# A change to a kernel

A Trainium2 kernel in Tile for eight cores. Each change is traced through the code before it is run; then its result is given, and at the end why.

## The inputs

From the reference program:

~~~python
D_MODEL = 1024
BATCH = 1
SEQ = 512
DEPTH = 1
GRID_W = 64
CTX_LEN = 256
N_HEADS = 8
QK_NOPE_DIM = 64
QK_ROPE_DIM = 32
V_HEAD_DIM = 64
Q_LORA_RANK = 384
KV_LORA_RANK = 256
ROPE_THETA = 10000.0
CONV_DIM = 512
CONV_WIDTH = 3
D_FF = 2816
Q_BLOCK = 128
EPS = 1e-6
ATTN_DIM = N_HEADS * V_HEAD_DIM
KV_END = KV_LORA_RANK
KR_END = KV_END + QK_ROPE_DIM
Q_END = KR_END + Q_LORA_RANK
CX_END = Q_END + CONV_DIM
CB_END = CX_END + CONV_DIM
CC_END = CB_END + CONV_DIM
GA_END = CC_END + D_MODEL
GC_END = GA_END + D_MODEL
IN_COLS = GC_END
kernel_name = 'hybrid_mla_shortconv_convffn_dit_block'
_drawn_inputs = setup_float32
def setup_float32(seed: int = 0) -> dict:
    key = jax.random.key(0)
    ks = jax.random.split(key, 24)
    L, D = DEPTH, D_MODEL
    def nrm(k, shape, fan_in, gain=1.0):
        return jax.random.normal(k, shape, jnp.float32) * (gain * fan_in ** -0.5)
    def norm_gain(k, shape):
        return 1.0 + 0.05 * jax.random.normal(k, shape, jnp.float32)
    def bias(k, shape):
        return 0.02 * jax.random.normal(k, shape, jnp.float32)
    return {
        'x': jax.random.normal(ks[0], (BATCH, SEQ, D), jnp.float32),
        'c': jax.random.normal(ks[1], (BATCH, D), jnp.float32),
        'ctx': jax.random.normal(ks[2], (BATCH, CTX_LEN, D), jnp.float32),
        'c_ctx': jax.random.normal(ks[3], (D,), jnp.float32),
        'w_ada': nrm(ks[4], (L, D, 6 * D), D, 0.5),
        'b_ada': bias(ks[5], (L, 6 * D)),
        'norm1_g': norm_gain(ks[6], (L, D)),
        'w_in': nrm(ks[7], (L, D, IN_COLS), D),
        'q_norm_g': norm_gain(ks[8], (L, Q_LORA_RANK)),
        'kv_norm_g': norm_gain(ks[9], (L, KV_LORA_RANK)),
        'w_uq': nrm(ks[10], (L, Q_LORA_RANK, N_HEADS * (QK_NOPE_DIM + QK_ROPE_DIM)), Q_LORA_RANK),
        'w_ukv': nrm(ks[11], (L, KV_LORA_RANK, N_HEADS * (QK_NOPE_DIM + V_HEAD_DIM)), KV_LORA_RANK),
        'conv_w': nrm(ks[12], (L, CONV_WIDTH, CONV_DIM), CONV_WIDTH),
        'conv_b': bias(ks[13], (L, CONV_DIM)),
        'w_attn_out': nrm(ks[14], (L, ATTN_DIM, D), ATTN_DIM),
        'w_conv_out': nrm(ks[15], (L, CONV_DIM, D), CONV_DIM),
        'w_o': nrm(ks[16], (L, D, D), D),
        'norm2_g': norm_gain(ks[17], (L, D)),
        'w_up': nrm(ks[18], (L, D, 2 * D_FF), D),
        'ffn_conv_w': nrm(ks[19], (L, CONV_WIDTH, 2 * D_FF), CONV_WIDTH),
        'ffn_conv_b': bias(ks[20], (L, 2 * D_FF)),
        'w_down': nrm(ks[21], (L, D_FF, D), D_FF),
        'final_g': norm_gain(ks[22], (D,)),
    }
def setup_float32(seed=0):
    import zlib
    import numpy as np
    out = dict(_drawn_inputs(seed))
    spreads = {}
    factors = {'ctx': 8.0,
     'c_ctx': 4.159,
     'norm1_g': 3.045,
     'q_norm_g': 8.0,
     'kv_norm_g': 8.0,
     'w_uq': 4.16,
     'conv_b': 26.147,
     'norm2_g': 3.579,
     'ffn_conv_b': 8.0}
    for name, (base, spread) in spreads.items():
        noise = np.random.default_rng([zlib.crc32(name.encode()), seed]).standard_normal(out[name].shape)
        drawn = base * np.exp(spread * noise) if base else spread * noise
        out[name] = __import__('jax').numpy.asarray(drawn.astype(out[name].dtype))
    for name, factor in factors.items():
        out[name] = (out[name] * factor).astype(out[name].dtype)
    return out
def setup_inputs():
    return {k: jnp.asarray(v).astype(jnp.bfloat16) for k, v in setup_float32(0).items()}
~~~

## The kernel

This version passes the check below. Lines that stand in the diff are not repeated here, as marked.

~~~python
import contextlib
import numpy as np
import ml_dtypes
from concourse import bass, mybir
AF = mybir.ActivationFunctionType
ALU = mybir.AluOpType
AX = mybir.AxisListType
BF = mybir.dt.bfloat16
F32 = mybir.dt.float32
R8 = ("core_a", "core_b", "hbm")
GROUPS = [list(range(8))]
EPS = 1e-6
def input_shard_spec():
    return {
        "w_ada": (None, R8, None),
        "c": (None, R8),
        "c_ctx": (R8,),
        "ctx": (None, R8, None),
        "conv_w": (None, None, R8),
        "conv_b": (None, R8),
        "w_down": (None, R8, None),
    }
def rope_tables():
    t = np.arange(512)
    inv = 10000.0 ** (-np.arange(0, 16, 2, dtype=np.float64) / 16)
    ang = np.stack([(t // 64)[:, None] * inv, (t % 64)[:, None] * inv], axis=1)
    cos = np.repeat(np.cos(ang)[:, :, None, :], 2, axis=2).reshape(512, 32)
    sin = np.sin(ang)
    sgn = np.stack([-sin, sin], axis=2).reshape(512, 32)
    tab = np.zeros((8, 128, 160))
    for r in range(8):
        own = slice(64 * r, 64 * r + 64)
        tab[r, 0:64, 0:64] = 1.0
        tab[r, 64:96, 0:64] = cos[own].T
        tab[r, 96:128, 0:64] = sgn[own].T
        tab[r, :, 0:64] *= 96 ** -0.5
        tab[r, 0:32, 64:128] = cos[own].T
        tab[r, 32:64, 64:128] = sgn[own].T
        tab[r, 0:32, 128:160] = 1.0
    dup = np.zeros((64, 128))
    for i in range(64):
        dup[i, 64 + i % 32] = 1.0
        dup[i, 96 + i % 32] = 1.0
    return tab.reshape(1024, 160), dup
def kernel(tc, ins, outs):
    nc = tc.nc
    out = outs[0]
    pid = nc.partition_id()
    tab_np, dup_np = rope_tables()
    tab_d = nc.inline_tensor(tab_np.astype(np.float32), name="ropetab")
    dup_d = nc.inline_tensor(dup_np.astype(np.float32), name="krdup")
    id_d = nc.inline_tensor(np.eye(128).astype(ml_dtypes.bfloat16), name="ident")
    V, S, T, G = nc.vector, nc.scalar, nc.tensor, nc.gpsimd
    def after(a, b):
# ... lines 55 to 69 stand in the diff
        def bank(name, dt=F32):
            return pools[0].tile([128, 512 if dt == F32 else 1024], dt, name=name, tag="bank", bufs=pools[1])
        def st(shape, name, dt=BF, **kw):
            return sb.tile(shape, dt, name=name, **kw)
        xr = st([96, 1024], "xr")
        ada = st([128, 6144], "ada", tag="ada")
        ccol = st([128, 2], "ccol")
        ident = st([128, 128], "ident_sb")
        prm = st([80, 128], "prm")
        wmk = st([128, 8, 320], "wmk")
        wmq = st([128, 8, 384], "wmq")
        loc = st([128, 160], "loc", F32)
        dup = st([64, 128], "dup", F32)
        wuq = st([128, 3, 768], "wuq", tag="rcv0")
        wukv = st([128, 2, 1024], "wukv", tag="rcv1")
        wc = st([128, 8, 3, 64], "wc")
        wg = st([128, 8, 2, 128], "wg")
        cw = st([8, 352], "cw")
        cw2 = st([4, 64], "cw2")
        wao = st([128, 4, 1024], "wao")
        wco = st([128, 4, 1024], "wco")
        wo = st([128, 8, 1024], "wo")
        wup = st([128, 8, 704], "wup", tag="fall1")
        wdn = st([128, 3, 1024], "wdn")
        w_in = ins["w_in"][0].rearrange("(k p) f -> p k f", p=128)
        w_up = ins["w_up"][0].rearrange("(k p) f -> p k f", p=128)
        x = ins["x"][0]
        sy = nc.sync.dma_start
        G.dma_start(out=ccol[:, 0:1], in_=ins["c"][:].rearrange("o p -> p o"))
        G.dma_start(out=ccol[:, 1:2], in_=ins["c_ctx"][:].unsqueeze(1))
        sy(out=ada[:, 0:1024], in_=ins["w_ada"][0][:, 0:1024])
        sy(out=xr[0:64], in_=x[bass.ds(pid * 64, 64), :])
        sy(out=xr[64:96], in_=ins["ctx"][0])
        sy(out=ada[:, 1024:2048], in_=ins["w_ada"][0][:, 1024:2048])
        sy(out=ident[:], in_=id_d[:])
        sy(out=prm[0:48], in_=ins["b_ada"].rearrange("o (t f) -> (o t) f", f=128))
        sy(out=prm[48:56], in_=ins["norm1_g"].rearrange("o (t f) -> (o t) f", f=128))
        sy(out=prm[72:75], in_=ins["q_norm_g"].rearrange("o (t f) -> (o t) f", f=128))
        sy(out=prm[75:77], in_=ins["kv_norm_g"].rearrange("o (t f) -> (o t) f", f=128))
# ... lines 109 to 114 stand in the diff
        epst = st([128, 1], "epst", F32)
        zer = st([128, 512], "zer")
        pr = st([64, 514], "pr")
        V.memset(zer[:], 0.0)
        V.memset(ones[:], 1.0)
        V.memset(epst[:], EPS)
        V.memset(pr[:, 0:1], 0.0)
        V.memset(pr[:, 513:514], 0.0)
        wcount = [0]
        def warm(n):
            wcount[0] += 1
            b = bank(f"warm{wcount[0]}")
            for i in range(n):
                T.matmul(b[:], zer[:, 0:128], zer[:], start=True, stop=True)
        warm(9)
        ch = st([128, 2], "ch", F32)
        ce = st([128, 2], "ce", F32)
        scf = st([128, 2], "scf", F32)
        schl = st([128, 2, 2], "schl")
        V.tensor_scalar(ch[:], ccol[:], -1.0, 80.0, ALU.mult, ALU.min)
        S.activation(ce[:], ch[:], AF.Exp)
        table(0, AF.Sqrt)
        V.tensor_scalar(ce[:], ce[:], 1.0, None, ALU.add)
        V.reciprocal(ce[:], ce[:])
# ... lines 139 to 156 stand in the diff
        sy(out=loc[:], in_=tab_d[bass.ds(pid * 128, 128), :])
        sy(out=dup[:], in_=dup_d[:])
        sy(out=wuq[:], in_=ins["w_uq"][0].rearrange("(k p) f -> p k f", p=128))
        sy(out=cw2[0:3], in_=ins["conv_w"][0])
        sy(out=cw2[3:4], in_=ins["conv_b"][:])
        fw = ins["ffn_conv_w"][0]
        fb = ins["ffn_conv_b"]
        for j in range(2):
            sy(out=cw[4 * j:4 * j + 3], in_=fw[:, bass.ds(pid * 352 + 2816 * j, 352)])
            sy(out=cw[4 * j + 3:4 * j + 4], in_=fb[:, bass.ds(pid * 352 + 2816 * j, 352)])
        junk = st([96, 1024], "junk")
        rsx = st([96, 1], "rsx", F32)
        dgh = st([96, 2, 96], "dgh")
        S.activation(junk[:], xr[:], AF.Square, scale=1.0 / 32, accum_out=rsx[:])
        S.activation(rsx[:], rsx[:], AF.Sqrt, bias=epst[0:96])
        V.reciprocal(rsx[:], rsx[:])
        V.tensor_scalar(dgh[:, 0], ident[0:96, 0:96], rsx[:], None, ALU.mult)
        V.scalar_tensor_tensor(dgh[:, 1], ident[0:96, 0:96], rsx[:], dgh[:, 0], ALU.mult, ALU.subtract)
        warm(2)
        xo = bank("xo", BF)
        xoT = st([128, 8, 64], "xoT")
        for k in range(8):
            T.transpose(xo[:, k * 64:(k + 1) * 64], xr[0:64, k * 128:(k + 1) * 128], ident[0:64, 0:64])
        ptx = big("ptx")
        for k in range(8):
            c0 = 512 * (k // 4) + 96 * (k % 4)
            for j in range(2):
                T.matmul(ptx[:, c0:c0 + 96], xr[:, k * 128:(k + 1) * 128], dgh[:, j], start=(j == 0), stop=(j == 1))
        px = [ptx[:, 512 * j:512 * j + 384].rearrange("p (k t) -> p k t", t=96) for j in range(2)]
        xcT = st([128, 8, 32], "xcT", F32)
        for j in range(2):
            S.copy(xcT[:, 4 * j:4 * j + 4], px[j][:, :, 64:96])
        pc = st([128, 80], "pc", F32)
        pt = bank("pt_prm", BF)
# ... lines 191 to 198 stand in the diff
                        pc[:, 0:16].unsqueeze(2).broadcast_to([128, 16, 2]), ALU.add)
        a1 = st([128, 8, 2], "a1", F32)
        V.scalar_tensor_tensor(a1[:], modu[:, 1], 1.0, pc[:, 48:56].unsqueeze(2).broadcast_to([128, 8, 2]), ALU.add, ALU.mult)
        hl = st([128, 8, 96], "hl")
        xnT = st([128, 8, 64], "xnT", F32)
        hct = st([128, 8, 32], "hct", F32)
        for j in range(2):
            sl = slice(4 * j, 4 * j + 4)
            V.tensor_tensor(xnT[:, sl], px[j][:, :, 0:64], a1[:, sl, 0:1].broadcast_to([128, 4, 64]), ALU.mult)
# ... lines 208 to 222 stand in the diff
        for lp, w, c0, m, o0, n in regions:
            for k in range(8):
                T.matmul(lp[0:m, o0:o0 + n], w[:, k, c0:c0 + m], hl[:, k, 0:n], start=(k == 0), stop=(k == 7))
        sqk = st([128, 192], "sqk")
        sqq = st([128, 192], "sqq")
# ... lines 228 to 243 stand in the diff
            T.matmul(sp[:, 0:96], ones[:], sqk[:, 96 * k:96 * k + 96], start=(k == 0), stop=(k == 1))
        for k in range(2):
            T.matmul(sp[0:96, 96:97], sqk[:, 96 * k:96 * k + 96], ones[:, 0:1], start=(k == 0), stop=(k == 1))
        krp = bank("krp")
        T.matmul(krp[:, 0:96], dup[:], krt[:], start=True, stop=True)
        for k in range(3):
            T.matmul(sp2[:, 0:64], ones[:], sqq[:, 64 * k:64 * k + 64], start=(k == 0), stop=(k == 2))
        rsb = st([128, 160], "rsb", F32)
        rst = st([96, 1], "rst", F32)
        krs = st([128, 96], "krs")
        S.activation(rsb[:, 0:96], sp[:, 0:96], AF.Sqrt, bias=epst[:])
        S.activation(rst[:], sp[0:96, 96:97], AF.Sqrt, bias=epst[0:96])
        S.copy(krs[64:128, :], krp[64:128, 0:96])
# ... lines 257 to 269 stand in the diff
        kp = big("kp")
        for h in range(8):
            c0 = 512 * (h // 4) + 96 * (h % 4)
            i = 0
            for cs in (chi, clo):
                for k in range(2):
                    T.matmul(kp[0:64, c0:c0 + 96], wukv[:, k, h * 128:h * 128 + 64], cs[:, 96 * k:96 * k + 96], start=(i == 0), stop=(i == 3))
                    i += 1
        kl = st([64, 8, 96], "kl")
        for j in range(2):
            V.tensor_tensor(kl[:, 4 * j:4 * j + 4, :], kp[0:64, 512 * j:512 * j + 384].rearrange("p (h t) -> p h t", t=96),
                            rsb[0:64, 0:96].unsqueeze(1).broadcast_to([64, 4, 96]), ALU.mult)
        vp = bank("vp")
        for k in range(2):
            T.matmul(vp[0:96, :].rearrange("p (h d) -> p h d", d=64), chi[:, 96 * k:96 * k + 96],
                     wukv[:, k, :].rearrange("p (h d) -> p h d", d=128)[:, :, 64:128], start=(k == 0), stop=(k == 1))
        vl = st([96, 8, 64], "vl")
        S.activation(vl[:].rearrange("p h d -> p (h d)"), vp[0:96, :], AF.Copy, scale=rst[:])
        table(1, AF.Tanh)
        qp = bank("qp")
        for h in range(8):
            i = 0
            for cs in (chi, clo):
                for k in range(3):
                    T.matmul(qp[:, h * 64:h * 64 + 64], wuq2[:, k, h, :], cs[:, 192 + 64 * k:256 + 64 * k], start=(i == 0), stop=(i == 5))
# ... lines 295 to 307 stand in the diff
        wao_d = ins["w_attn_out"][0].rearrange("(k p) f -> p k f", p=128)
        wco_d = ins["w_conv_out"][0].rearrange("(k p) f -> p k f", p=128)
        wo_d = ins["w_o"][0].rearrange("(k p) f -> p k f", p=128)
        def loads(w, d, n):
            for j in range(0, w.shape[1], n):
                chain.append(sy(out=w[:, j:j + n], in_=d[:, j:j + n]))
        loads(wco, wco_d, 1)
        for j in range(2, 6):
            chain.append(sy(out=ada[:, 1024 * j:1024 * j + 1024], in_=ins["w_ada"][0][:, 1024 * j:1024 * j + 1024]))
        loads(wo, wo_d, 1)
        loads(wao, wao_d, 1)
        after(chain[0], dl)
        for i in range(3, len(chain)):
            after(chain[i], chain[i - 3])
        h2 = hall[:].rearrange("p k r t -> p k (r t)")
        sbg = st([64, 512], "sbg")
# ... lines 324 to 331 stand in the diff
                T.matmul(p[0:m, :], w[:, k], h2[:, k, :], start=(k == 0), stop=(k == 7))
            return p
        widths = (128, 128, 96, 128, 128, 96)
        cols = (0, 128, 256, 352, 480, 608)
        pw = bank("pw", BF)
        T.transpose(pw[0:64, 32:36], cw2[:], ident[0:4, 0:4])
        for j in range(3):
# ... lines 339 to 355 stand in the diff
        rsm = st([128, 4], "rsm", F32)
        oT = st([64, 8, 64], "oT")
# ... lines 358 to 365 stand in the diff
            V.reduce_max(nmx[:, t:t + 1], s[:, 0:768], AX.X, negate=True)
            Ps[t] = st([128, 768], "P", tag="P", bufs=3)
            S.activation(Ps[t][:], s[:, 0:768], AF.Exp, bias=nmx[:, t:t + 1], accum_out=sm[:, t:t + 1])
        def xproj(half):
            if half == 0:
                gps["x"] = bank("xp")
            for k in range(4 * half, 4 * half + 4):
                T.matmul(gps["x"][:], wc[:, k, 0:2, :].rearrange("p j f -> p (j f)"), h2[:, k, :], start=(k == 0), stop=(k == 7))
# ... lines 374 to 386 stand in the diff
                gps[j] = bank(f"gp{j}")
            for k in range(4 * half, 4 * half + 4):
                T.matmul(gps[j][:], wg[:, k, j, :], h2[:, k, :], start=(k == 0), stop=(k == 7))
            if half:
                S.activation(gt[:, j, :], gps[j][:], AF.Tanh, scale=0.5)
        def diag(t):
            V.reciprocal(rsm[:, t:t + 1], sm[:, t:t + 1])
# ... lines 394 to 419 stand in the diff
        take(0)
        zmul()
# ... lines 422 to 455 stand in the diff
            chain.append(sy(out=wup[:, :, 352 * j:352 * j + 352], in_=w_up[:, :, bass.ds(pid * 352 + 2816 * j, 352)]))
        chain.append(sy(out=wdn[:, 0:2, :], in_=ins["w_down"][0][0:256].rearrange("(k p) f -> p k f", p=128)))
        chain.append(sy(out=wdn[0:96, 2, :], in_=ins["w_down"][0][256:352]))
        after(chain[0], lo)
# ... lines 460 to 472 stand in the diff
            for k in range(4):
                T.matmul(yc[:, m * 64:m * 64 + 64], wco[:, k, m * 128:(m + 1) * 128], zall[:, 2 * k, :], start=(k == 0), stop=(k == 3))
        t2 = st([128, 8, 64], "t2")
        V.scalar_tensor_tensor(t2[:], g16[:, 8:16], 1.0, yc[:].rearrange("p (m t) -> p m t", t=64), ALU.add, ALU.mult)
        S.copy(paired(oall)[64:128, :, 0], paired(oall)[0:64, :, 1])
        ya = [bank("ya0"), bank("ya1")]
        t1 = st([128, 8, 64], "t1")
        for j in range(2):
            for m in range(4 * j, 4 * j + 4):
                for k in range(4):
                    T.matmul(ya[j][:, (m % 4) * 64:(m % 4) * 64 + 64], wao[:, k, m * 128:(m + 1) * 128], oall[:, 2 * k, :], start=(k == 0), stop=(k == 3))
            sl = slice(4 * j, 4 * j + 4)
# ... lines 485 to 491 stand in the diff
        wp = [bank("wp0"), bank("wp1")]
        for j in range(2):
            for m in range(4 * j, 4 * j + 4):
                for k in range(8):
                    T.matmul(wp[j][:, (m % 4) * 64:(m % 4) * 64 + 64], wo[:, k, m * 128:(m + 1) * 128], t1[:, k, :], start=(k == 0), stop=(k == 7))
            sl = slice(4 * j, 4 * j + 4)
# ... lines 498 to 504 stand in the diff
        warm(12)
        rs2 = st([128, 64], "rs2", F32)
        S.activation(rs2[:], ssp[:, 0:64], AF.Sqrt, bias=epst[:])
# ... lines 508 to 519 stand in the diff
        ups = {}
        def up_part(i, j, kh):
            w, c0 = widths[i], cols[i + 3 * j]
            if kh == 0:
                ups[i, j] = bank(f"up{i}_{j}")
            for k in range(4):
                T.matmul(ups[i, j][0:w, :], wup[:, 4 * kh + k, c0:c0 + w],
                         hfa[kh][:, k].rearrange("p r t -> p (r t)"), start=(kh == 0 and k == 0), stop=(kh == 1 and k == 3))
        upad = st([96, 514], "upad")
# ... lines 529 to 557 stand in the diff
            for k in ks:
                w = widths[k]
                T.matmul(dps[c][:], wdn[0:w, k, c * 128:(c + 1) * 128], act[0:w, k, :], start=(k == 0), stop=(k == 2))
        up_part(0, 1, 0)
# ... lines 562 to 588 stand in the diff
                S.activation(part[:, c, :], dps[c][:], AF.Copy, scale=modl[:, 24 + c:25 + c])
# ... lines 590 to 597 stand in the diff
        nsp = bank("nsp")
        fps = [bank("fp0"), bank("fp1")]
        for hh in range(2):
            for q in (2 * hh, 2 * hh + 1):
                o0 = 128 * (q % 2)
                for r in range(8):
                    T.matmul(fps[hh][:, o0:o0 + 128], ident[:], rv[q][:, r].rearrange("p c t -> p (c t)"), start=(r == 0), stop=(r == 7))
            xs = x2[:, hh * 4:hh * 4 + 4, :]
            V.tensor_tensor(xs.rearrange("p c t -> p (c t)"), fps[hh][:, 0:256], x1T[:, hh * 4:hh * 4 + 4, :].rearrange("p c t -> p (c t)"), ALU.add)
            S.activation(sq2[:, hh * 4:hh * 4 + 4, :], xs, AF.Square, scale=1.0 / 32)
            V.tensor_tensor(x2b[:, hh * 4:hh * 4 + 4, :], xs, pc[:, 64 + hh * 4:68 + hh * 4].unsqueeze(2).broadcast_to([128, 4, 64]), ALU.mult)
        for c in range(8):
            T.matmul(nsp[0:64, 0:1], sq2[:, c, :], ones[:, 0:1], start=(c == 0), stop=(c == 7))
# ... lines 611 to 623 stand in the diff
~~~

## The check

Each version is built for the chip and then run in the instruction-level simulator with its race detector on. The run must end, and the outputs must be finite and agree with the reference within bounds. A version can fail by a data race, a semaphore race, a deadlock, NaN or inf, wrong values, a read of memory that it has not written, or a refusal by the build. The simulator fills memory that was never written with NaN and refuses most reads of bytes that still belong to an earlier tile. Tile gives a tile its slot at its first write; tiles of one tag take their slots in the order in which the code first writes them, while other ready work may be reordered; a deadlock over slots is found when the kernel is built. The race detector takes semaphore waits and drains, with what follows from them, as order. Queue order serves between TensorE's matmuls and transposes, except in the row-tile case below; on another engine it does not order a compute instruction's write after an earlier compute instruction's read, whatever the distance. It also counts as data races, when nothing orders them, two engines on one PSUM bank and 32-partition quadrant, reads included; two matmuls from different row tiles of one tiling mode into one bank and quadrant; and two Pool instructions in which different Q7 cores both read or both write the same 16 partitions, the cores being counted from each operand's start partition. A wait on an engine's compute instruction covers its earlier compute instructions. Most reads of SBUF or PSUM bytes last written under another tensor's name are refused, padding included.

## Change 1, to the kernel above

~~~diff
--- before.py
+++ after.py
@@ -55,15 +55,18 @@
         tc.add_manual_dep(a.ins, b.ins.name,
                           mybir.DependencyInfo(mybir.DependencyClass.Sync, mybir.DependencyReason.DATA),
                           reason="order of issue")
+    state = {"next": 0}
     def exchange(*parts):
-        dsts = [p[0] for p in parts]
-        with tc.collective(replica_groups=GROUPS, shared_outs=dsts, sems=len(parts)) as cc:
-            incs = [cc.remote_dma_broadcast_einops(d, s, remote_sem=cc.sems[i], **{form: pat})
-                    for i, (d, s, form, pat) in enumerate(parts)]
-            for i, d in enumerate(dsts):
-                cc.wait_inc(cc.sems[i], incs[i], acquire=[d])
+        cc, first = state["cc"], state["next"]
+        state["next"] += len(parts)
+        incs = [cc.remote_dma_broadcast_einops(d, s, remote_sem=cc.sems[first + i], **{form: pat})
+                for i, (d, s, form, pat) in enumerate(parts)]
+        def arrive(which=range(len(parts))):
+            for i in which:
+                cc.wait_inc(cc.sems[first + i], incs[i], acquire=[parts[i][0]])
+        return arrive
     with tc.manual_schedule(engines={mybir.EngineType.SP, mybir.EngineType.PE, mybir.EngineType.DVE, mybir.EngineType.Activation, mybir.EngineType.Pool}), tc.sbuf_pool(name="sb", bufs=1) as sb, \
-            contextlib.ExitStack() as stack:
+            contextlib.ExitStack() as stack, contextlib.ExitStack() as links:
         pools = [stack.enter_context(tc.tile_pool(name="ps", bufs=1, space=bass.MemoryType.PSUM)), 4]
         def big(name, rows=128):
             return pools[0].tile([rows, 1024], F32, name=name, tag="big", bufs=2)
@@ -109,6 +112,20 @@
         sy(out=prm[56:64], in_=ins["norm2_g"].rearrange("o (t f) -> (o t) f", f=128))
         sy(out=prm[64:72], in_=ins["final_g"].rearrange("(t f) -> t f", f=128))
         dmy = st([1, 8], "dmy", F32)
+        allp_a = st([128, 8, 32], "allp_a", F32)
+        allp_b = st([128, 8, 32], "allp_b", F32)
+        hall = st([128, 8, 8, 64], "hall", tag="fall0")
+        KT = st([128, 8, 96], "KT")
+        qT = st([128, 8, 64], "qT")
+        vv = st([96, 8, 64], "vv")
+        zall = st([128, 8, 64], "zall")
+        gall = st([128, 8, 2, 64], "gall")
+        oall = st([128, 8, 64], "oall")
+        hfa = [st([128, 4, 8, 64], f"hfa{j}") for j in range(2)]
+        rv = [st([128, 8, 2, 64], f"rcv{q}") for q in range(4)]
+        state["cc"] = links.enter_context(tc.collective(
+            replica_groups=GROUPS, sems=16,
+            shared_outs=[t[:] for t in (allp_a, allp_b, hall, KT, qT, vv, zall, gall, oall, *hfa, *rv)]))
         def table(i, func):
             S.activation(dmy[:, i:i + 1], epst[0:1], func)
         ones = st([128, 128], "ones")
@@ -139,18 +156,17 @@
         V.tensor_tensor(scf[:], ce[:], ccol[:], ALU.mult)
         V.tensor_copy(schl[:, 0], scf[:])
         V.tensor_tensor(schl[:, 1], scf[:], schl[:, 0], ALU.subtract)
-        def mod_part(name, t0, n, nv):
+        def mod_part(name, t0, n, nv, allp):
             mp = bank("mp_" + name)
             for t in range(n):
                 for j in range(nv):
                     T.matmul(mp[:, nv * t:nv * t + nv], ada[:, (t0 + t) * 128:(t0 + t + 1) * 128], schl[:, j, 0:nv], start=(j == 0), stop=(j == nv - 1))
             part = st([128, nv * n], "part_" + name, F32)
-            allp = st([128, 8, nv * n], "allp_" + name, F32)
             red = st([128, n, nv], "red_" + name, F32)
             trig = V.tensor_copy(part[:], mp[:, 0:nv * n])
-            exchange((allp[:], part[:], "repeat", "R p f -> S p R f"))
-            return lambda: V.tensor_reduce(red[:].rearrange("p t v -> p (t v)"), allp[:].rearrange("p r f -> p f r"), AX.X, ALU.add), red, trig
-        reduce_a, red, mod_a = mod_part("a", 0, 16, 2)
+            arrive = exchange((allp[:], part[:], "repeat", "R p f -> S p R f"))
+            return arrive, lambda: V.tensor_reduce(red[:].rearrange("p t v -> p (t v)"), allp[:].rearrange("p r f -> p f r"), AX.X, ALU.add), red, trig
+        arrive_a, reduce_a, red, mod_a = mod_part("a", 0, 16, 2, allp_a)
         after(sy(out=wmk[:, :, 0:288], in_=w_in[:, :, 0:288]), mod_a)
         sy(out=wmq[:], in_=w_in[:, :, 288:672])
         sy(out=wukv[:], in_=ins["w_ukv"][0].rearrange("(k p) f -> p k f", p=128))
@@ -191,8 +207,9 @@
         T.transpose(pt[:, 0:77], prm[0:77, :], ident[0:77, 0:77])
         V.tensor_copy(pc[:, 0:77], pt[:, 0:77])
         for h in range(2):
-            G.tensor_copy(wmk[:, :, 288:320].rearrange("p k (a h j) -> p k a h j", a=2, h=2)[:, :, :, h],
-                          wmk[:, :, 256:288].rearrange("p k (a h j) -> p k a h j", a=2, h=2)[:, :, :, 1 - h])
+            S.copy(wmk[:, :, 288:320].rearrange("p k (a h j) -> p k a h j", a=2, h=2)[:, :, :, h],
+                   wmk[:, :, 256:288].rearrange("p k (a h j) -> p k a h j", a=2, h=2)[:, :, :, 1 - h])
+        arrive_a()
         reduce_a()
         modu = st([128, 2, 8, 2], "modu", F32)
         V.tensor_tensor(modu[:].rearrange("p c t v -> p (c t) v"), red[:],
@@ -208,15 +225,14 @@
             G.tensor_tensor(hct[:, sl], xcT[:, sl], a1[:, sl, 1:2].broadcast_to([128, 4, 32]), ALU.mult)
             mh = V.tensor_tensor(hl[:, sl, 0:64], xnT[:, sl], modu[:, 0, sl, 0:1].broadcast_to([128, 4, 64]), ALU.add)
             G.tensor_tensor(hl[:, sl, 64:96], hct[:, sl], modu[:, 0, sl, 1:2].broadcast_to([128, 4, 32]), ALU.add)
-        hall = st([128, 8, 8, 64], "hall", tag="fall0")
-        exchange((hall[:], hl[:, :, 0:64], "repeat", "R p k t -> S p k R t"))
+        hall_in = exchange((hall[:], hl[:, :, 0:64], "repeat", "R p k t -> S p k R t"))
         V.tensor_copy(xoT[:].rearrange("p k t -> p (k t)"), xo[:, 0:512])
         for j in range(3):
             l = sy(out=wc[:, :, j, :], in_=w_in[:, :, bass.ds(pid * 64 + 672 + 512 * j, 64)])
             if j == 0:
                 after(l, mh)
         sy(out=wg[:], in_=w_in[:, :, bass.ds(pid * 256 + 2208, 256)].rearrange("p k (c f) -> p k c f", c=2))
-        warm(3)
+        warm(7)
         lk, lq = bank("lk"), bank("lq")
         regions = [(lk, wmk, 0, 128, 0, 96), (lk, wmk, 128, 128, 96, 96), (lk, wmk, 256, 64, 192, 96),
                    (lq, wmq, 0, 128, 0, 64), (lq, wmq, 128, 128, 64, 64), (lq, wmq, 256, 128, 128, 64)]
@@ -228,16 +244,18 @@
         krt = st([64, 96], "krt", F32)
         chi = st([128, 384], "chi")
         clo = st([128, 384], "clo")
-        def hilo(lp, i0, n, g, o0):
+        groups = [(lk, 0, 96, 75, 0), (lk, 96, 96, 76, 96), (lq, 0, 64, 72, 192), (lq, 64, 64, 73, 256), (lq, 128, 64, 74, 320)]
+        def lows(which):
+            for lp, i0, n, g, o0 in which:
+                V.scalar_tensor_tensor(clo[:, o0:o0 + n], lp[:, i0:i0 + n], pc[:, g:g + 1], chi[:, o0:o0 + n], ALU.mult, ALU.subtract)
+        S.activation(sqk[:], lk[:, 0:192], AF.Square, scale=1.0 / 16)
+        for lp, i0, n, g, o0 in groups[:2]:
             V.tensor_scalar(chi[:, o0:o0 + n], lp[:, i0:i0 + n], pc[:, g:g + 1], None, ALU.mult)
-            V.scalar_tensor_tensor(clo[:, o0:o0 + n], lp[:, i0:i0 + n], pc[:, g:g + 1], chi[:, o0:o0 + n], ALU.mult, ALU.subtract)
-        S.activation(sqk[:], lk[:, 0:192], AF.Square, scale=1.0 / 16)
+        lows(groups[:2])
         V.tensor_tensor(krt[:], lk[0:64, 192:288], loc[0:64, 64:160], ALU.mult)
-        hilo(lk, 0, 96, 75, 0)
-        hilo(lk, 96, 96, 76, 96)
         S.activation(sqq[:], lq[:, 0:192], AF.Square, scale=384 ** -0.5)
-        for k in range(3):
-            hilo(lq, 64 * k, 64, 72 + k, 192 + 64 * k)
+        for lp, i0, n, g, o0 in groups[2:]:
+            S.activation(chi[:, o0:o0 + n], lp[:, i0:i0 + n], AF.Copy, scale=pc[:, g:g + 1])
         sp = bank("sp")
         sp2 = bank("sp2")
         for k in range(2):
@@ -257,13 +275,14 @@
         S.activation(rsb[:, 96:160], sp2[:, 0:64], AF.Sqrt, bias=epst[:])
         V.reciprocal(rst[:], rst[:])
         V.reciprocal(rsb[:, 0:96], rsb[:, 0:96])
+        lows(groups[2:])
         tq = st([128, 64], "tq", F32)
         V.reciprocal(rsb[:, 96:160], rsb[:, 96:160])
         V.tensor_tensor(tq[:], loc[:, 0:64], rsb[:, 96:160], ALU.mult)
         wuq2 = st([128, 3, 8, 128], "wuq2")
         wq4 = wuq[:].rearrange("p k (n d) -> p k n d", d=96)
         for k in range(3):
-            (V.tensor_copy if k == 1 else S.copy)(wuq2[:, k, :, 0:96], wq4[:, k])
+            (G.tensor_copy if k == 2 else V.tensor_copy)(wuq2[:, k, :, 0:96], wq4[:, k])
             for h in range(2):
                 G.tensor_copy(wuq2[:, k, :, 96:128].rearrange("p n (a h j) -> p n a h j", a=2, h=2)[:, :, :, h],
                               wq4[:, k, :, 64:96].rearrange("p n (a h j) -> p n a h j", a=2, h=2)[:, :, :, 1 - h])
@@ -295,13 +314,15 @@
                     i += 1
         ql = st([128, 8, 64], "ql")
         mq = V.tensor_tensor(ql[:], qp[:].rearrange("p (h t) -> p h t", t=64), tq[:].unsqueeze(1).broadcast_to([128, 8, 64]), ALU.mult)
-        KT = st([128, 8, 96], "KT")
-        qT = st([128, 8, 64], "qT")
-        vv = st([96, 8, 64], "vv")
-        exchange((KT[0:64], kl[:], "rearrange", "R p S t -> S p R t"),
-                 (KT[64:128], krs[64:128, :], "repeat", "R p t -> S p R t"),
-                 (vv[:], vl[:], "rearrange", "R p S t -> S p R t"),
-                 (qT[:], ql[:], "rearrange", "R p S t -> S p R t"))
+        kv_in = exchange((KT[0:64], kl[:], "rearrange", "R p S t -> S p R t"),
+                         (KT[64:128], krs[64:128, :], "repeat", "R p t -> S p R t"),
+                         (vv[:], vl[:], "rearrange", "R p S t -> S p R t"),
+                         (qT[:], ql[:], "rearrange", "R p S t -> S p R t"))
+        hall_in()
+        kv_in()
+        V2 = st([128, 6, 64], "V2")
+        for a in range(4):
+            G.tensor_copy(V2[32 * a:32 * a + 32, 4:6, :], vv[64:96].rearrange("p (r a) d -> p r a d", a=4)[:, :, a])
         dly = st([128, 512], "dly", F32)
         dl = S.copy(dly[:], ql[:].rearrange("p h t -> p (h t)"))
         chain = []
@@ -324,8 +345,6 @@
         sx = st([64, 512], "sx")
         gt = st([128, 2, 512], "gt")
         zT = st([64, 8, 64], "zT")
-        zall = st([128, 8, 64], "zall")
-        gall = st([128, 8, 2, 64], "gall")
         def proj(name, w, m):
             p = bank(name)
             for k in range(8):
@@ -339,17 +358,16 @@
             T.transpose(pw[0:widths[j], j * 8:j * 8 + 8], cw[:, cols[j]:cols[j] + widths[j]], ident[0:8, 0:8])
         w2c = st([64, 4], "w2c", F32)
         V.tensor_copy(w2c[:], pw[0:64, 32:36])
-        d2 = st([64, 3, 64], "d2")
         fc = st([128, 3, 8], "fc", F32)
         for k in range(3):
-            V.tensor_scalar(d2[:, k, :], ident[0:64, 0:64], w2c[:, k:k + 1], None, ALU.mult)
             V.tensor_copy(fc[0:widths[k], k, :], pw[0:widths[k], k * 8:k * 8 + 8])
         cp = proj("cp", wc[:, :, 2, :], 64)
         S.copy(sx[:], cp[0:64, :])
+        for two in range(2):
+            S.copy(V2[64 * two:64 * two + 64, 0:4, :], vv[0:64].rearrange("p (r two) d -> p r two d", two=2)[:, :, two])
         dtap = st([96, 3, 128], "dtap")
         for k in range(3):
             G.tensor_scalar(dtap[:, k, :], ident[0:96, :], fc[0:96, 2, k:k + 1], None, ALU.mult)
-        K2 = KT[:].rearrange("p r t -> p (r t)")
         Q2 = qT[:].rearrange("p r t -> p (r t)")
         nmx = st([128, 4], "nmx", F32)
         sm = st([128, 4], "sm", F32)
@@ -358,8 +376,9 @@
         Ps, ss, PTs = {}, {}, {}
         def scores(t):
             s = big(f"s{t}")
-            for n0, n1 in ((0, 512), (512, 768)):
-                T.matmul(s[:, n0:n1], Q2[:, t * 128:(t + 1) * 128], K2[:, n0:n1], start=True, stop=True)
+            for n0, k0, n in ((0, 0, 64), (512, 64, 32)):
+                T.matmul(s[:, n0:n0 + 8 * n].rearrange("p (r t) -> p r t", t=n), Q2[:, t * 128:(t + 1) * 128],
+                         KT[:, :, k0:k0 + n], start=True, stop=True)
             ss[t] = s
         def soft(t):
             s = ss[t]
@@ -374,13 +393,15 @@
         def zmul():
             V.tensor_tensor(pr[:, 1:513], gps["x"][0:64, :], sx[:], ALU.mult)
             S.copy(sbg[:], gps["x"][64:128, :])
-        def zconv():
-            gps["z"] = bank("zp")
-            for k in range(3):
-                T.matmul(gps["z"][0:64, :], d2[:, k, :], pr[:, k:k + 512], start=(k == 0), stop=(k == 2))
-        def zout():
-            V.scalar_tensor_tensor(zT[:].rearrange("p s t -> p (s t)"), gps["z"][0:64, :], w2c[:, 3:4], sbg[:], ALU.add, ALU.mult)
-            exchange((zall[0:64], zT[:], "rearrange", "R p S t -> S p R t"))
+        cz = st([64, 512], "cz", F32)
+        def zstep(i):
+            if i == 0:
+                S.activation(cz[:], pr[:, 0:512], AF.Identity, scale=w2c[:, 0:1], bias=w2c[:, 3:4])
+            elif i < 3:
+                V.scalar_tensor_tensor(cz[:], pr[:, i:i + 512], w2c[:, i:i + 1], cz[:], ALU.mult, ALU.add)
+            else:
+                V.tensor_tensor(zT[:].rearrange("p s t -> p (s t)"), cz[:], sbg[:], ALU.mult)
+                return exchange((zall[0:64], zT[:], "rearrange", "R p S t -> S p R t"))
         gps = {}
         def gate(j, half):
             if half == 0:
@@ -394,26 +415,26 @@
             dgs[t] = st([128, 128], "dg", tag="dg", bufs=2)
             V.tensor_scalar(dgs[t][:], ident[:], rsm[:, t:t + 1], None, ALU.mult)
         def flip(t):
-            PTs[t] = st([96, 8, 128], "PT", tag="PT", bufs=2)
+            PTs[t] = st([128, 6, 128], "PT", tag="PT", bufs=2)
             for j in range(2):
                 pjs[t, j] = bank(f"p{j}_{t}")
-                for k in range(4):
-                    T.matmul(pjs[t, j][0:96, k * 128:(k + 1) * 128], Ps[t][:, (4 * j + k) * 96:(4 * j + k + 1) * 96], dgs[t][:], start=True, stop=True)
+                for k in range(4 - 2 * j):
+                    T.matmul(pjs[t, j][:, k * 128:(k + 1) * 128], Ps[t][:, (4 * j + k) * 128:(4 * j + k + 1) * 128], dgs[t][:], start=True, stop=True)
         def take(t):
-            for j in range(2):
-                (S.copy if j else V.tensor_copy)(PTs[t][:, 4 * j:4 * j + 4].rearrange("p k q -> p (k q)"), pjs[t, j][0:96, :])
+            V.tensor_copy(PTs[t][:, 0:4].rearrange("p k q -> p (k q)"), pjs[t, 0][:])
+            S.copy(PTs[t][:, 4:6].rearrange("p k q -> p (k q)"), pjs[t, 1][:, 0:256])
         def values(t):
             ops[t] = bank(f"op{t}")
-            for k in range(8):
-                T.matmul(ops[t][0:64, 0:128], vv[:, k, :], PTs[t][:, k, :], start=(k == 0), stop=(k == 7))
+            for k in range(6):
+                T.matmul(ops[t][0:64, 0:128], V2[:, k, :], PTs[t][:, k, :], start=(k == 0), stop=(k == 5))
         def put(t):
             return V.tensor_copy(oT[:, 2 * t:2 * t + 2].rearrange("p s t -> p (s t)"), ops[t][0:64, 0:128])
         dgs, pjs, ops = {}, {}, {}
+        xproj(0)
         scores(0)
         scores(1)
         soft(0)
         soft(1)
-        xproj(0)
         xproj(1)
         diag(0)
         flip(0)
@@ -422,34 +443,39 @@
         scores(2)
         diag(1)
         gate(0, 0)
+        flip(1)
         values(0)
-        flip(1)
         soft(2)
+        zstep(0)
         take(1)
         put(0)
         scores(3)
-        zconv()
+        zstep(1)
         diag(2)
         gate(0, 1)
+        flip(2)
         values(1)
-        flip(2)
         soft(3)
         take(2)
+        zstep(2)
         put(1)
-        zout()
+        diag(3)
         gate(1, 0)
-        diag(3)
+        flip(3)
         values(2)
-        flip(3)
+        z_in = zstep(3)
         take(3)
+        gate(1, 1)
         put(2)
-        reduce_b, red2, _ = mod_part("b", 16, 32, 1)
-        gate(1, 1)
+        g_in = exchange((gall[:], gt[:], "rearrange", "R p c (S t) -> S p R c t"))
         values(3)
         lo = put(3)
-        oall = st([128, 8, 64], "oall")
-        exchange((oall[0:64], oT[:], "rearrange", "R p S t -> S p R t"),
-                 (gall[:], gt[:], "rearrange", "R p c (S t) -> S p R c t"))
+        z_in()
+        o_in = exchange((oall[0:64], oT[:], "rearrange", "R p S t -> S p R t"))
+        arrive_b, reduce_b, red2, _ = mod_part("b", 16, 32, 1, allp_b)
+        g_in()
+        o_in()
+        arrive_b()
         table(2, AF.Sqrt)
         chain = []
         for j in range(2):
@@ -460,13 +486,9 @@
         def paired(a):
             return a[:].rearrange("p (r two) t -> p r two t", two=2)
         V.tensor_copy(paired(zall)[64:128, :, 0], paired(zall)[0:64, :, 1])
-        reduce_b()
         modl = st([128, 32], "modl", F32)
-        V.tensor_tensor(modl[:], red2[:, :, 0], pc[:, 16:48], ALU.add)
         g1h = st([128, 8], "g1h", F32)
-        V.tensor_scalar(g1h[:], modl[:, 0:8], 0.5, None, ALU.mult)
         a2 = st([128, 8], "a2", F32)
-        V.scalar_tensor_tensor(a2[:], modl[:, 16:24], 1.0, pc[:, 56:64], ALU.add, ALU.mult)
         g16 = gall[:].rearrange("p r c t -> p (r c) t")
         yc = bank("yc")
         for m in range(8):
@@ -485,7 +507,11 @@
             V.scalar_tensor_tensor(t1[:, 4 * j:4 * j + 4], g16[:, 4 * j:4 * j + 4], 1.0,
                                    ya[j][:, 0:256].rearrange("p (m t) -> p m t", t=64), ALU.add, ALU.mult)
             V.tensor_tensor(t1[:, sl], t1[:, sl], t2[:, sl], ALU.add)
-        warm(3)
+        reduce_b()
+        V.tensor_tensor(modl[:], red2[:, :, 0], pc[:, 16:48], ALU.add)
+        V.tensor_scalar(g1h[:], modl[:, 0:8], 0.5, None, ALU.mult)
+        V.scalar_tensor_tensor(a2[:], modl[:, 16:24], 1.0, pc[:, 56:64], ALU.add, ALU.mult)
+        warm(2)
         x1T = st([128, 8, 64], "x1T", F32)
         sq1 = st([128, 8, 64], "sq1")
         xa = st([128, 8, 64], "xa", F32)
@@ -498,7 +524,7 @@
             V.tensor_tensor(x1T[:, sl], wp[j][:, 0:256].rearrange("p (m t) -> p m t", t=64), g1h[:, sl].unsqueeze(2).broadcast_to([128, 4, 64]), ALU.mult)
             V.tensor_tensor(x1T[:, sl], x1T[:, sl], xoT[:, sl], ALU.add)
             S.activation(sq1[:, sl], x1T[:, sl], AF.Square, scale=1.0 / 32)
-            V.tensor_tensor(xa[:, sl], x1T[:, sl], a2[:, sl].unsqueeze(2).broadcast_to([128, 4, 64]), ALU.mult)
+            G.tensor_tensor(xa[:, sl], x1T[:, sl], a2[:, sl].unsqueeze(2).broadcast_to([128, 4, 64]), ALU.mult)
         ssp = bank("ssp")
         for k in range(8):
             T.matmul(ssp[:, 0:64], ones[:], sq1[:, k, :], start=(k == 0), stop=(k == 7))
@@ -508,12 +534,12 @@
         table(4, AF.Silu)
         V.reciprocal(rs2[:], rs2[:])
         hf = st([128, 8, 64], "hf")
-        hfa = [st([128, 4, 8, 64], f"hfa{j}") for j in range(2)]
         for j in range(2):
             sl = slice(4 * j, 4 * j + 4)
             V.tensor_tensor(xa[:, sl], xa[:, sl], rs2[:].unsqueeze(1).broadcast_to([128, 4, 64]), ALU.mult)
             V.tensor_tensor(hf[:, sl], xa[:, sl], modl[:, 8 + 4 * j:12 + 4 * j].unsqueeze(2).broadcast_to([128, 4, 64]), ALU.add)
-        exchange(*[(hfa[j][:], hf[:, 4 * j:4 * j + 4], "repeat", "R p k t -> S p k R t") for j in range(2)])
+        hf_in = exchange(*[(hfa[j][:], hf[:, 4 * j:4 * j + 4], "repeat", "R p k t -> S p k R t") for j in range(2)])
+        hf_in()
         stack.close()
         pools[:] = [stack.enter_context(tc.tile_pool(name="ps2", bufs=1, space=bass.MemoryType.PSUM)), 8]
         act = st([128, 3, 512], "act")
@@ -529,29 +555,36 @@
         V.memset(upad[:, 0:1], 0.0)
         V.memset(upad[:, 513:514], 0.0)
         cvs = {}
-        def conv(i, j):
+        cv = {}
+        def tap(i, j):
             w, f0 = widths[i], 4 * j
-            u = ups[i, j]
-            cv = st([128, 512], "cv", F32, tag="cv", bufs=2)
+            cv[i, j] = st([128, 512], "cv", F32, tag=f"cv{j}", bufs=2)
             cvs[i, j] = st([128, 512], "cvb", tag=f"cvb{j}", bufs=2)
-            S.activation(cv[0:w, :], u[0:w, :], AF.Identity, scale=fc[0:w, i, f0 + 1:f0 + 2], bias=fc[0:w, i, f0 + 3:f0 + 4])
-            V.scalar_tensor_tensor(cv[0:w, 1:512], u[0:w, 0:511], fc[0:w, i, f0:f0 + 1], cv[0:w, 1:512], ALU.mult, ALU.add)
-            V.tensor_copy(cvs[i, j][0:w, 511:512], cv[0:w, 511:512])
-            V.scalar_tensor_tensor(cvs[i, j][0:w, 0:511], u[0:w, 1:512], fc[0:w, i, f0 + 2:f0 + 3], cv[0:w, 0:511], ALU.mult, ALU.add)
-        def finish(i):
+            S.activation(cv[i, j][0:w, :], ups[i, j][0:w, :], AF.Identity, scale=fc[0:w, i, f0 + 1:f0 + 2], bias=fc[0:w, i, f0 + 3:f0 + 4])
+        def left(i, j):
+            w, f0 = widths[i], 4 * j
+            c = cv[i, j]
+            V.scalar_tensor_tensor(c[0:w, 1:512], ups[i, j][0:w, 0:511], fc[0:w, i, f0:f0 + 1], c[0:w, 1:512], ALU.mult, ALU.add)
+            G.tensor_copy(cvs[i, j][0:w, 511:512], c[0:w, 511:512])
+        def right(i, j):
+            w, f0 = widths[i], 4 * j
+            V.scalar_tensor_tensor(cvs[i, j][0:w, 0:511], ups[i, j][0:w, 1:512], fc[0:w, i, f0 + 2:f0 + 3], cv[i, j][0:w, 0:511], ALU.mult, ALU.add)
+        gsx = {}
+        def silu(i):
             w = widths[i]
-            gs = st([128, 512], "gs", tag="gs", bufs=2)
+            gsx[i] = st([128, 512], "gs", tag="gs", bufs=2)
             if i < 2:
-                S.activation(gs[0:w, :], cvs[i, 0][0:w, :], AF.Silu)
+                S.activation(gsx[i][0:w, :], cvs[i, 0][0:w, :], AF.Silu)
             else:
                 gc = bank("gc")
                 for k in range(3):
                     T.matmul(gc[0:w, :], dtap[0:w, k, 0:w], upad[0:w, k:k + 512], start=(k == 0), stop=(k == 2))
-                S.activation(gs[0:w, :], gc[0:w, :], AF.Silu, bias=fc[0:w, i, 3:4])
-            V.tensor_tensor(act[0:w, i, :], cvs[i, 1][0:w, :], gs[0:w, :], ALU.mult)
+                S.activation(gsx[i][0:w, :], gc[0:w, :], AF.Silu, bias=fc[0:w, i, 3:4])
+        def gated(i):
+            w = widths[i]
+            V.tensor_tensor(act[0:w, i, :], cvs[i, 1][0:w, :], gsx[i][0:w, :], ALU.mult)
         dps = {}
         part = st([128, 8, 512], "dpart", tag="ada")
-        rv = [st([128, 8, 2, 64], f"rcv{q}") for q in range(4)]
         def down(c, ks):
             if c not in dps:
                 dps[c] = bank(f"dp{c}")
@@ -562,27 +595,42 @@
         up_part(0, 0, 0)
         up_part(1, 1, 0)
         up_part(0, 1, 1)
-        conv(0, 1)
+        tap(0, 1)
         up_part(0, 0, 1)
-        conv(0, 0)
-        finish(0)
+        tap(0, 0)
+        left(0, 1)
+        left(0, 0)
+        right(0, 1)
+        right(0, 0)
+        silu(0)
         up_part(1, 1, 1)
-        conv(1, 1)
+        tap(1, 1)
+        left(1, 1)
+        gated(0)
         for kh in range(2):
             up_part(1, 0, kh)
-        conv(1, 0)
-        finish(1)
+        tap(1, 0)
+        right(1, 1)
+        left(1, 0)
         for kh in range(2):
             up_part(2, 1, kh)
-        conv(2, 1)
+        tap(2, 1)
+        right(1, 0)
+        silu(1)
+        left(2, 1)
+        gated(1)
+        right(2, 1)
         for kh in range(2):
             up_part(2, 0, kh)
         S.copy(upad[:, 1:513], ups[2, 0][0:96, :])
-        for c in range(2):
-            down(c, (0, 1))
-        finish(2)
-        for c in range(2, 7):
-            down(c, (0, 1))
+        for c in range(4):
+            down(c, (0,))
+        silu(2)
+        gated(2)
+        for c in range(4, 7):
+            down(c, (0,))
+        for c in range(7):
+            down(c, (1,))
         for c in range(8):
             down(c, (2,) if c < 7 else (0, 1, 2))
             if c % 2:
@@ -590,8 +638,9 @@
             else:
                 V.tensor_scalar(part[:, c, :], dps[c][:], modl[:, 24 + c:25 + c], None, ALU.mult)
         table(5, AF.Sqrt)
-        exchange(*[(rv[q][:], part[:, 2 * q:2 * q + 2], "rearrange", "R p c (S t) -> S p R c t") for q in range(4)])
+        rv_in = exchange(*[(rv[q][:], part[:, 2 * q:2 * q + 2], "rearrange", "R p c (S t) -> S p R c t") for q in range(4)])
         warm(5)
+        rv_in()
         x2 = st([128, 8, 64], "x2", F32)
         x2b = st([128, 8, 64], "x2b")
         sq2 = st([128, 8, 64], "sq2")
@@ -611,13 +660,18 @@
         rs3 = st([64, 1], "rs3", F32)
         S.activation(rs3[:], nsp[0:64, 0:1], AF.Sqrt, bias=epst[0:64])
         V.reciprocal(rs3[:], rs3[:])
-        ot = bank("ot", BF)
+        ot = [bank("ot0", BF), bank("ot1", BF)]
         for c in range(8):
-            T.transpose(ot[0:64, c * 128:(c + 1) * 128], x2b[:, c, :], ident[:])
+            T.transpose(ot[c // 4][0:64, (c % 4) * 128:(c % 4 + 1) * 128], x2b[:, c, :], ident[:])
         fin = st([64, 1024], "fin")
-        V.tensor_scalar(fin[:, 0:512], ot[0:64, 0:512], rs3[:], None, ALU.mult)
-        S.activation(fin[:, 512:1024], ot[0:64, 512:1024], AF.Copy, scale=rs3[:])
+        V.tensor_scalar(fin[:, 0:512], ot[0][0:64, 0:512], rs3[:], None, ALU.mult)
+        S.activation(fin[:, 512:1024], ot[1][0:64, 0:512], AF.Copy, scale=rs3[:])
+        links.close()
         fall = [st([64, 8, 512], f"fall{j}", tag=f"fall{j}") for j in range(2)]
-        exchange(*[(fall[j][:], fin[:, 512 * j:512 * j + 512], "repeat", "R p f -> S p R f") for j in range(2)])
+        with tc.collective(replica_groups=GROUPS, shared_outs=[f[:] for f in fall], sems=2) as cc:
+            incs = [cc.remote_dma_broadcast_einops(fall[j][:], fin[:, 512 * j:512 * j + 512], remote_sem=cc.sems[j], repeat="R p f -> S p R f")
+                    for j in range(2)]
+            for j in range(2):
+                cc.wait_inc(cc.sems[j], incs[j], acquire=[fall[j][:]])
         for j in range(2):
             sy(out=out[0].rearrange("(r p) f -> p r f", p=64)[:, :, 512 * j:512 * j + 512], in_=fall[j][:])
~~~

### Trace

1. Hunks in diff order.
- `exchange`: one shared `cc`; semaphores indexed from `state["next"]`; waits move into `arrive`. `links` stack added.
- New block: all receive tiles created early; `tc.collective(... sems=16, shared_outs=[...])` entered there. Tags touched: `fall0` (hall), `rcv0..3` (rv).
- `mod_part`: takes `allp`, returns `arrive`.
- `wmk` swap moves Pool→ScalarE; `arrive_a()` before `reduce_a()`.
- `hall_in`; `warm(7)`.
- `chi` for lq on ScalarE, `lows` split; `wuq2` copies re-engined.
- KT/vv/qT exchange, `V2` fill; `d2` removed.
- `scores` column order, `PT` to [128,6,128], `zstep` with `cz`, reordered loop.
- `reduce_b` later; `xa` on Pool; `hf_in`.
- FFN convolution split, `cv{j}` tags, `down` order.
- `rv_in`, two `ot` banks, `links.close()`, separate collective for `fall`.

2. Do the semaphore indices stay inside `sems=16`? Calls in code order: part a takes 0; hall 1; kv 2–5; z 6; gate 7; o 8; part b 9; hf 10–11; rv 12–15. The last is index 15, 16 used. Each is used by one broadcast, and `first` is captured per call. No sharing.

3. Is each arrival waited for before its first read? `arrive_a()` precedes `reduce_a()`; `hall_in()` and `kv_in()` precede `V2`, `proj` and `scores`; `z_in()`, `g_in()`, `o_in()` and `arrive_b()` precede `paired(zall)`, `yc`, `oall` and `reduce_b()`; `hf_in()` precedes `up_part`; `rv_in()` precedes `fps`. All `which` ranges are full, so every acquire names the tile read. Closed.

4. Is the key permutation consistent? `scores` writes columns 0–511 as (r,t<64) and 512–767 as (r,t 64..95). Block k=0 holds r=0,1; k=3 holds r=6,7. `V2[64*two:..., 0:4]` takes `(r two)` from `vv[0:64]`: slot 0 gets r=0,1, slot 3 gets 6,7. Block 4 holds r=0..3 at 32 rows each; `V2[32*a:..., 4:6]` with `(r a)`, a=4, gives slot 4 r=0..3 and slot 5 r=4..7. `flip` does 4 then 2 blocks, `values` runs k=0..5. Softmax reads all of `s[:, 0:768]`, and both matmuls fill it. The first is 512 columns, one bank; the second 256, another bank. Values agree.

5. Are the `V2` Pool copies a conflict? For a=0..3 the read starts at partition 64 each time, so core 0 reads 64–79 and core 1 reads 80–95 every time; the writes start at 32a, disjoint. Same core per read block, no overlap in writes.

6. `zstep`: i=0 writes all 512 columns with tap 0 plus `w2c[:, 3:4]`; i=1,2 add `pr[:, i:i+512]`, last column 513, zeroed by memset. i=3 multiplies by `sbg`. This matches the removed three-tap sum. `cz` is written before it is read, by `S.activation`.

7. Do four `bank` slots suffice in the attention loop? First trip: x, p0_0, p1_0, then gp0; x is released by `zmul`, the p banks by `take(0)`. `flip(1)` plus `values(0)` gives gp0, p0_1, p1_1, op0: four. Middle: `gate(0,1)` frees gp0, `take(1)` and `put(0)` free the rest in line. Last: gp1, p0_3, p1_3, op2, likewise four. No cycle there. In `ps2`: six ups, dp0, dp1 fill eight; dp2 and dp3 reuse up0 banks, gc and dp4 the up1 banks, dp5 and dp6 the up2 banks, dp7 takes gc's. Each earlier reader is traced before. Closed.

8. `hilo` split: `lows(groups[2:])` needs `chi` columns 192–383 from ScalarE, issued earlier, and `clo` is complete before the `qp` loop. `pc[:, g:g+1]` is an fp32 [128,1] scale, legal. `xa` on Pool reads only SBUF (`x1T`, `a2`), and `G.tensor_copy(cvs...)` reads `c`, SBUF; GPSIMD has no PSUM operand here.

9. Now tags. `fall{j}` shares with `hall` (`fall0`) and `wup` (`fall1`); the new code closes `links` first and opens a second collective for `fall`. What of `rcv0` and `rcv1`? The unchanged lines are `wuq = st([128, 3, 768], "wuq", tag="rcv0")` and `wukv = st([128, 2, 1024], "wukv", tag="rcv1")`, in a pool with `bufs=1`. `rv = [st([128, 8, 2, 64], f"rcv{q}") ...]` passes no tag, so the name given is the tag on the natural reading; rv[0] and wuq then share one slot.

10. Who first writes that slot? Before the change, `rv` was made and its collective opened at the end, long after `wuq` had been read by the `wuq2` copies and `wukv` by `kp` and `vp`. Now the collective is entered right after `dmy`, with `*rv` in `shared_outs`. Opening it must make those buffers available to peers, and peers may write only to an address that is fixed. So rv[0] and rv[1] take their slots at the opening. The loads come later: `sy(out=wukv[:], ...)` after `mod_a`, and `sy(out=wuq[:], ...)` after that.

11. When does rv[0] let go? Its last reader is `T.matmul(fps[hh]..., rv[q][:, r]...)`, at the end. The load of wukv waits for rv[1]'s release. That release needs `rv_in()`, which needs `part`, `hfa`, x1T, oall, KT, and so `kp`, which reads `wukv`. The same circle runs through `wuq` → `wuq2` → `qp` → qT. With one slot per tag neither can move: a cycle over slots, which the build finds.

12. Could the opening not claim the slot? Then rv's first write would be its exchange after wuq's last read, and the order would be safe. The treatment of `fall` apart from `hall` suggests that listing a tile in `shared_outs` does hold its slot. The Trainium skill does not say how `shared_outs` is treated; this stays the main doubt.

13. Weighing: indices, permutation, waits and banks hold. The one fault found is the early `shared_outs` listing of rv[0] and rv[1], whose tags belong to `wuq` and `wukv` loaded later. It does not depend on schedule and would be met at build. The forecast is a deadlock over slots.

Verdict before the run: it deadlocks (chance of passing: 27 in 100).

### Result

The version deadlocked.

~~~text
concourse.bass_interp.DeadlockException: Deadlock detected!
Tile wukv_119 (needed by I-231, InstDMACopy from kernel.py::172) is waiting for a slot of tag 'rcv1' of pool 'sb' (bufs=1); all of that tag's slots are held by rcv1_155.
If the tiles on a line above must be live at the same time, raise bufs= for their tag or give some of them another tag.
Core 0, ins I-232, InstDMACopy from kernel.py::173 deadlocked waiting for instruction I-231, InstDMACopy from kernel.py::172 to start in instruction I-232
Core 0, ins I-233, InstDMACopy from kernel.py::174 deadlocked waiting for instruction I-232, InstDMACopy from kernel.py::173 to start in instruction I-233
Core 0, ins I-234, InstDMACopy from kernel.py::175 deadlocked waiting for instruction I-233, InstDMACopy from kernel.py::174 to start in instruction I-234
Core 0, ins I-235, InstDMACopy from kernel.py::176 deadlocked waiting for instruction I-234, InstDMACopy from kernel.py::175 to start in instruction I-235
Core 0, ins I-236, InstDMACopy from kernel.py::177 deadlocked waiting for instruction I-235, InstDMACopy from kernel.py::176 to start in instruction I-236
Core 0, ins I-237, InstDMACopy from kernel.py::181 deadlocked waiting for instruction I-232, InstDMACopy from kernel.py::173 to start in instruction I-237
Core 0, ins I-237, InstDMACopy from kernel.py::181 deadlocked waiting for instruction I-236, InstDMACopy from kernel.py::177 to start in instruction I-237
Core 0, ins I-238, InstDMACopy from kernel.py::182 deadlocked waiting for instruction I-237, InstDMACopy from kernel.py::181 to start in instruction I-238
Core 0, ins I-239, InstDMACopy from kernel.py::181 deadlocked waiting for instruction I-238, InstDMACopy from kernel.py::182 to start in instruction I-239
Core 0, ins I-240, InstDMACopy from kernel.py::182 deadlocked waiting for instruction I-239, InstDMACopy from kernels/tile_own_7
~~~

## Trying a fix

Step 11: `wukv_119` waits for `rcv1`, held by `rcv1_155`; `wuq` meets the same on `rcv0`. Both can borrow tags first written much later. Separately, the `V2` Pool copies start at partitions 64 and 32a, `dtap` at 0: different Q7 cores share partitions, and if the two are unordered VectorE must copy.

~~~diff
--- before.py
+++ after.py
@@ -84,6 +84,6 @@
         loc = st([128, 160], "loc", F32)
         dup = st([64, 128], "dup", F32)
-        wuq = st([128, 3, 768], "wuq", tag="rcv0")
-        wukv = st([128, 2, 1024], "wukv", tag="rcv1")
+        wuq = st([128, 3, 768], "wuq", tag="wdn")
+        wukv = st([128, 2, 1024], "wukv", tag="fall1")
         wc = st([128, 8, 3, 64], "wc")
         wg = st([128, 8, 2, 128], "wg")
@@ -323,5 +323,5 @@
         V2 = st([128, 6, 64], "V2")
         for a in range(4):
-            G.tensor_copy(V2[32 * a:32 * a + 32, 4:6, :], vv[64:96].rearrange("p (r a) d -> p r a d", a=4)[:, :, a])
+            V.tensor_copy(V2[32 * a:32 * a + 32, 4:6, :], vv[64:96].rearrange("p (r a) d -> p r a d", a=4)[:, :, a])
         dly = st([128, 512], "dly", F32)
         dl = S.copy(dly[:], ql[:].rearrange("p h t -> p (h t)"))
~~~

`wuq` precedes `wdn`, and `wukv` precedes `wup` and `fall[1]`; the early readers finish before `lo` releases the late loads, so no circle remains. The borrowed slots (6144 and 11264 bytes) already hold 4608 and 4096, and `rcv0` and `rcv1` shrink to 2048 each. VectorE then waits for `vv`, whose arrival needs nothing behind it in that queue. The remaining risk is a fault in the larger change that the deadlock hid. Chance of passing: 68 in 100.

The patched version passed the check.

The run confirms that the borrowed tags end the deadlock and that the `V2` copies may stand on VectorE; nothing was run on a chip. The tag lines cure the fault for the check. No message names Pool, and no run bears the Pool hazard out. By the rule of the check it is a fault, whichever tensors are meant, only when nothing orders the two: the `V2` copies read partitions 64 to 79 with core 0, `dtap` reads them in `ident[0:96]` with core 4, but nothing printed shows that Tile leaves the two unordered. "VectorE must copy" says too much, since a wait between the Pool instructions would also serve. That hunk, untested alone, gives up the change's Pool copy and makes VectorE's later work wait for `vv`.

## Why change 1 failed

A tile keeps its tag's one slot until its last use is done; the message names the waiting tile and the holder, the code gives the circle. Before the change `rv` was created just before the down projection, and its own collective opened only at the exchange of `part`, after `wuq` and `wukv` had been read. The two lifetimes on each tag therefore followed one another. The early `shared_outs` listing removed that order.

On a chip. The build stops while the instructions are being ordered, so no program exists and nothing reaches a chip.

The trace in hindsight. Steps 9 to 11 decided it. The message confirms the `rcv1` half; the `rcv0` half is built alike but is not named there, and both tags were freed in one patch, so it is likely only. Step 12 was the open doubt, whether listing a tile in `shared_outs` takes its slot; the result settles that it does. Step 10 had inferred that from the need for a fixed peer address; its conclusion turned out right, though the message does not give the reason. Step 1 overstates in saying that all receive tiles are created early: the two `fall` tiles are still created at the end, in a collective of their own, as step 9 notes. The trace named no second fault, and no run showed one; the Pool hazard was raised only with the try. Step 5 is right about the four `V2` copies among themselves, but it did not compare them with the Pool instructions on `dtap`, so it does not clear them.

To carry over. When receive tiles move into the `shared_outs` of a collective opened early, list every tile that shares a tag with them, and check that each such tile's last use precedes the opening, that its first write can wait for the receive tile's release without that release depending on it (as `fall` waits for `hall`), or that `bufs` leaves room for both.
